# A change to a kernel

A Trainium2 kernel in raw Bass for eight cores. Each change is traced through the code before it is run; then its result is given, and at the end why.

## The inputs

From the reference program:

~~~python
D_MODEL = 1024
BATCH = 1
SEQ = 1024
DEPTH = 1
CHUNK = 64
EPS = 1e-6
SSM_HEADS = 16
SSM_HEAD_DIM = 64
SSM_WIDTH = SSM_HEADS * SSM_HEAD_DIM
SSM_GROUPS = 2
D_STATE = 128
SSM_CONV = 4
XBC_WIDTH = SSM_WIDTH + 2 * SSM_GROUPS * D_STATE
ATTN_HEADS = 16
KV_HEADS = 4
HEAD_DIM = 64
ATTN_WIDTH = ATTN_HEADS * HEAD_DIM
KV_WIDTH = KV_HEADS * HEAD_DIM
WINDOW = 128
WINDOW_CHUNKS = WINDOW // CHUNK
ROPE_DIMS = HEAD_DIM // 4
ROPE_THETA = 500000.0
MIX_WIDTH = SSM_WIDTH + ATTN_WIDTH
IN_WIDTH = SSM_WIDTH + XBC_WIDTH + SSM_HEADS + ATTN_WIDTH + 2 * KV_WIDTH
D_FF = 2816
FFN_CONV = 3
kernel_name = 'hymba_ssd_swa_sink_convglu_block'
_drawn_inputs = setup_inputs
def setup_inputs(seed: int = 0) -> dict:
    key = jax.random.key(seed)
    ks = jax.random.split(key, 20)
    f32 = jnp.float32
    x = jax.random.normal(ks[0], (BATCH, SEQ, D_MODEL), f32)
    offset = jax.random.randint(ks[1], (BATCH, 1), 0, 1024) * CHUNK
    positions = (offset + jnp.arange(SEQ)[None, :]).astype(jnp.int32)
    norm_mix = 1.0 + 0.02 * jax.random.normal(ks[2], (DEPTH, D_MODEL), f32)
    w_in = jax.random.normal(ks[3], (DEPTH, D_MODEL, IN_WIDTH), f32) * D_MODEL ** -0.5
    conv_w = jax.random.normal(ks[4], (DEPTH, SSM_CONV, XBC_WIDTH), f32) * SSM_CONV ** -0.5
    conv_b = 0.02 * jax.random.normal(ks[5], (DEPTH, XBC_WIDTH), f32)
    dt0 = jnp.exp(jax.random.uniform(ks[6], (DEPTH, SSM_HEADS), f32, np.log(1e-3), np.log(1e-1)))
    dt_bias = dt0 + jnp.log(-jnp.expm1(-dt0))
    a_log = jnp.log(jax.random.uniform(ks[7], (DEPTH, SSM_HEADS), f32, 1.0, 16.0))
    d_skip = 1.0 + 0.1 * jax.random.normal(ks[8], (DEPTH, SSM_HEADS), f32)
    ssm_norm = 1.0 + 0.02 * jax.random.normal(ks[9], (DEPTH, SSM_WIDTH), f32)
    q_norm = 1.0 + 0.02 * jax.random.normal(ks[10], (DEPTH, HEAD_DIM), f32)
    k_norm = 1.0 + 0.02 * jax.random.normal(ks[11], (DEPTH, HEAD_DIM), f32)
    sinks = 0.5 * jax.random.normal(ks[12], (DEPTH, ATTN_HEADS), f32)
    w_out = jax.random.normal(ks[13], (DEPTH, MIX_WIDTH, D_MODEL), f32) * MIX_WIDTH ** -0.5
    norm_ffn = 1.0 + 0.02 * jax.random.normal(ks[14], (DEPTH, D_MODEL), f32)
    w_ffn_in = jax.random.normal(ks[15], (DEPTH, D_MODEL, 2 * D_FF), f32) * D_MODEL ** -0.5
    ffn_conv_w = jax.random.normal(ks[16], (DEPTH, FFN_CONV, D_FF), f32) * FFN_CONV ** -0.5
    ffn_conv_b = 0.02 * jax.random.normal(ks[17], (DEPTH, D_FF), f32)
    w_ffn_out = jax.random.normal(ks[18], (DEPTH, D_FF, D_MODEL), f32) * D_FF ** -0.5
    return {'x': x, 'positions': positions, 'norm_mix': norm_mix, 'w_in': w_in,
            'conv_w': conv_w, 'conv_b': conv_b, 'dt_bias': dt_bias, 'a_log': a_log,
            'd_skip': d_skip, 'ssm_norm': ssm_norm, 'q_norm': q_norm, 'k_norm': k_norm,
            'sinks': sinks, 'w_out': w_out, 'norm_ffn': norm_ffn, 'w_ffn_in': w_ffn_in,
            'ffn_conv_w': ffn_conv_w, 'ffn_conv_b': ffn_conv_b, 'w_ffn_out': w_ffn_out}
def setup_inputs(seed=0):
    import zlib
    import numpy as np
    out = dict(_drawn_inputs(seed))
    spreads = {}
    factors = {'norm_mix': 2.829,
     'conv_b': 2.997,
     'ssm_norm': 4.523,
     'q_norm': 8.0,
     'k_norm': 8.0,
     'sinks': 8.0,
     'norm_ffn': 4.507,
     'ffn_conv_b': 6.382,
     'd_skip': 40.526}
    for name, (base, spread) in spreads.items():
        noise = np.random.default_rng([zlib.crc32(name.encode()), seed]).standard_normal(out[name].shape)
        drawn = base * np.exp(spread * noise) if base else spread * noise
        out[name] = __import__('jax').numpy.asarray(drawn.astype(out[name].dtype))
    for name, factor in factors.items():
        out[name] = (out[name] * factor).astype(out[name].dtype)
    return out
~~~

## The kernel

This version passes the check below. Parts that the changes do not touch are left out, as marked.

~~~python
from contextlib import ExitStack
import numpy as np
import concourse.bass as bass
from concourse import mybir
F32 = mybir.dt.float32
F32R = mybir.dt.float32r
I32 = mybir.dt.int32
ACT = mybir.ActivationFunctionType
ALU = mybir.AluOpType
AX = mybir.AxisListType
NCORES = 8
P = 128
L = 1024
D = 1024
NK = D // P
# ... lines 16 to 18 left out
SSM_H, SSM_P, SSM_G, STATE, SSM_CONV = 16, 64, 2, 128, 4
SSM_W = SSM_H * SSM_P
Q_H, KV_H, HD, CHUNK = 16, 4, 64, 64
# ... lines 22 to 29 left out
D_FF = 2816
NF = D_FF // P
FFN_CONV = 3
BIG = 1e30
OWN = L // NCORES
HALO = FFN_CONV - 1
NE = OWN + HALO
# ... lines 37 to 40 left out
NQ, QC0 = OWN + QPAD, L - OWN - QPAD
# ... lines 42 to 44 left out
NCHUNK = L // NCH
PRE_T = KEY0 // P
# ... lines 47 to 57 stand in the diff
    if _f < NF:
        FFN_ORDER.append(("gate", _f))
    if _f + GROUP < NF:
        FFN_ORDER.append(("value", _f + GROUP))
    if _f >= DOWN_LAG:
        FFN_ORDER.append(("down", _f - DOWN_LAG))
WINDOWS = [("k", 0), ("k", 1), ("v", 0), ("v", 1), ("C", 0), ("C", 1)] + [("q", n) for n in range(8)]
LATE_WINDOWS = [("z", n) for n in range(8)]
COLUMNS = {"k": (KEY0, NKEY), "v": (KEY0, NKEY), "C": (CC0, NC_), "q": (QC0, NQ), "z": (E0, NE)}
NPAIR = len(WINDOWS) // 2
PAIRS = (WINDOWS + LATE_WINDOWS)[::2]
BLOCKS = [("B", g) for g in range(SSM_G)] + [("x", j) for j in range(NK)]
UNITS = WINDOWS + BLOCKS + LATE_WINDOWS + [("attn", m) for m in range(NK)] + [("ssm", m) for m in range(NK)] + FFN_ORDER
# ... lines 71 to 73 left out
SPLIT = [UNIT[name] for name in BLOCKS] + [UNIT[name] for name in FFN_ORDER if name[0] != "gate"]
SPLIT_NO = {UNITS[u]: n for n, u in enumerate(SPLIT)}
NBUF = 3
def buf(n):
    return n % 2 if n < NB else (n - NB) % NBUF
# ... lines 79 to 85 left out
NVEC = _n
# ... lines 87 to 90 left out
NCST = _n
# ... lines 92 to 97 left out
class Chain:
    def __init__(self, eng, sem):
        self.eng, self.sem, self.n = eng, sem, 0
    def link(self, ins, meanwhile=lambda: None):
        ins.then_inc(self.sem, 1)
        self.n += 1
        meanwhile()
        self.eng.wait_ge(self.sem, self.n)
def over(ap, n):
    return ap.unsqueeze(1).to_broadcast([ap.shape[0], n, ap.shape[1]])
def each(ap, n):
    return ap.unsqueeze(2).to_broadcast([ap.shape[0], ap.shape[1], n])
def share(nc, ctx, *groups):
    size = lambda group: sum(-(-int(np.prod(shape[1:])) // 8) * 8 for _, shape, _ in group)
    most, out = max(size(g) for g in groups), {}
    for n, group in enumerate(groups):
        last = n == len(groups) - 1
        with ExitStack() as brief:
# ... lines 116 to 118 left out
            if last and size(group) < most:
                ctx.enter_context(nc.sbuf_tensor(f"rest_of_{group[0][0]}", [P, most - size(group)], F32))
    return out
def build():
# ... lines 123 to 133 left out
    sb = lambda name, shape, dt=F32: ctx.enter_context(nc.sbuf_tensor(name, shape, dt))
    sem = lambda name: ctx.enter_context(nc.semaphore(name))
    vec, cst = sb("vec_sb", [P, NVEC]), sb("cst_sb", [P, NCST])
# ... lines 137 to 145 left out
    xd = [sb(f"xd{n}", [P, NE]) for n in range(2)]
    CT = sb("CT", [P, SSM_G, NE])
    zy = sb("zy", [P, 2, NK, NE])
# ... lines 149 to 154 stand in the diff
    top, ntop, sink_arg, sink_exp, row_sum, inv = (sb(n, [P, 17]) for n in ("top", "ntop", "sink_arg", "sink_exp", "row_sum", "inv"))
# ... lines 156 to 161 stand in the diff
                  ("k_wide", [P, 8, HD], F32), ("craw", [P, 2, NC_], F32), ("cconv", [P, 2, NE], F32), ("rest_of_scan", [P, scan_size // 4], F32),
                  ("rest", [P, 2, NKEY], F32), ("qraw", [P, 8 * NQ], F32), ("turned", [P, 2, NKEY], F32), ("qsq", [P, 8 * NQ], F32)],
# ... lines 164 to 166 left out
    x_sb, aT, probT, ang, turns, wave, ksq, k_wide, craw, cconv, rest, qraw, turned, qsq = (
        late[n] for n in ("x_sb", "aT", "probT", "ang", "turns", "wave", "ksq", "k_wide", "craw", "cconv", "rest", "qraw", "turned", "qsq"))
# ... lines 169 to 184 stand in the diff
    x_sq = [sq.rearrange("p (k t) -> p k t", k=NK) for sq in (flat3(zy)[:, 0:NK * NCH], three["conv"][:, :, :].rearrange("p a b -> p (a b)"))]
    k_wave, q_wave = turns, rest[:, :, 0:NQ]
    first = share(nc, ctx, [("hT", [P, NK, 2, L], F32R)],
                  [(f"raw{s}", [P, D], F32) for s in range(EARLY_SLOTS, SLOTS)] + [("w_hi2", [P, D], F32R), ("w_lo2", [P, D], F32R)]
# ... lines 189 to 193 left out
    psum = lambda name, banks: ctx.enter_context(nc.psum_tensor(name, [P, banks, 512], F32))
    pa, pt, pu = psum("ps_proj", 4), psum("ps_turn", 2), psum("ps_attn", 2)
    ident, ones, upto, after, pair, half, fold = (cst[:, CST[n]] for n in ("ident", "ones", "upto", "after", "pair", "half", "fold"))
# ... lines 197 to 199 left out
    flat = lambda ap: ap.rearrange("p a b -> p (a b)")
# ... lines 201 to 216 left out
    decay_ps = pu[:, 1, 0:2 * NE]
# ... lines 218 to 228 left out
    vec_in, cst_in, pos_in, wdt_in, xe_in, out_stored = (sem(n) for n in ("vec_in", "cst_in", "pos_in", "wdt_in", "xe_in", "out_stored"))
    x_in = [sem(f"x_in{n}") for n in range(NCHUNK + 1)]
    raw_in = [sem(f"raw_in{n}") for n in range(SLOTS)]
    w_hi_done, w_lo_done, used, split_used, taken = (sem(n) for n in ("w_hi_done", "w_lo_done", "used", "split_used", "taken"))
    eps_set, x_squared, x_scaled, x_halved, x_summed, rms_done, rs_done, h_hi, h_lo, h_kept = (
        sem(n) for n in ("eps_set", "x_squared", "x_scaled", "x_halved", "x_summed", "rms_done", "rs_done", "h_hi", "h_lo", "h_kept"))
    vector_step, pool_step = sem("vector_step"), sem("pool_step")
    angles, waved = sem("angles"), sem("waved")
    k_sq, k_perm, k_ss, k_ms_done, k_widened, k_rs_turned, k_cos, k_done = (
        sem(n) for n in ("k_sq", "k_perm", "k_ss", "k_ms_done", "k_widened", "k_rs_turned", "k_cos", "k_done"))
    q_sq, q_perm, q_ss, q_ms_done, q_rs_done, q_cos, q_done = (
        sem(n) for n in ("q_sq", "q_perm", "q_ss", "q_ms_done", "q_rs_done", "q_cos", "q_done"))
    v_turned, v_done, c_conv, c_silu = (sem(n) for n in ("v_turned", "v_done", "c_conv", "c_silu"))
# ... lines 242 to 247 stand in the diff
        sem(n) for n in ("half_done", "pre_done", "conv_begun", "conv_done", "silu", "turned_x", "tile_read", "cb_mm", "st_mm", "st_copied"))
    spread_done, decay_mm, seg_done, w_exp, c_exp, W_done, Ce_done, xd_done, y_mm, y_done = (
        sem(n) for n in ("spread_done", "decay_mm", "seg_done", "w_exp", "c_exp", "W_done", "Ce_done", "xd_done", "y_mm", "y_done"))
    z_silu, gated, y_sq, e_added, e_summed, e_rms, e_rs_done, mixS_done = (
        sem(n) for n in ("z_silu", "gated", "y_sq", "e_added", "e_summed", "e_rms", "e_rs_done", "mixS_done"))
    attn_added, xn_done, xn_sq, h2_done, xn_turned, xnT_done = (
        sem(n) for n in ("attn_added", "xn_done", "xn_sq", "h2_done", "xn_turned", "xnT_done"))
    rs_turned, token_rs_done = sem("rs_turned"), sem("token_rs_done")
    h2_hi, h2_lo, value_copied, value_turned = (sem(n) for n in ("h2_hi", "h2_lo", "value_copied", "value_turned"))
    gate_read, cv_begun, cv_done, cv_silu, hidf_done, hid_hi, hid_lo, left_made, o_left, o_right = (
        sem(n) for n in ("gate_read", "cv_begun", "cv_done", "cv_silu", "hidf_done", "hid_hi", "hid_lo", "left_made", "o_left", "o_right"))
# ... lines 259 to 267 left out
    with ctx, nc.Block() as block:
        @block.sync
        def _(sp):
            def unit(u):
                if u == U_OUT:
                    sp.wait_ge(split_used, NB)
                    sp.dma_start(xe[:, :, :], xe_d).then_inc(xe_in, 16)
                if BEFORE[u] in SPLIT and slot(u) >= EARLY_SLOTS and u < U_OUT + SLOTS:
                    sp.wait_ge(split_used, NB)
# ... lines 277 to 288 left out
            sp.dma_start(cst[:, :], cst_d).then_inc(cst_in, 16)
# ... lines 290 to 302 left out
            for n in range(2):
                cols = slice(n * 512, (n + 1) * 512)
# ... lines 305 to 308 left out
        def _(act):
            def split_hi(n):
                wait_raw(act, SPLIT[n])
                if PRIOR[n] is not None:
                    act.wait_ge(split_used, PRIOR[n] + 1)
                nc.scalar.activation(w_hi[buf(n)][:, :], raw[slot(SPLIT[n])][:, :], ACT.Copy).then_inc(w_hi_done, 1)
# ... lines 315 to 336 left out
            def exps(a):
# ... lines 338 to 342 left out
                nc.scalar.activation(sink_exp[:, cs], sink_arg[:, cs], ACT.Exp).then_inc(exp_done, 1)
            def copy_probT(a):
                act.wait_ge(prob_turned, a + 1)
                n = 1 if a == 0 else 8
                nc.scalar.activation(probT[:, 0:n, :], marks[:, 0:n, :], ACT.Copy).then_inc(probT_done, 1)
# ... lines 348 to 360 left out
            def decay_exps(j):
# ... lines 362 to 364 left out
                nc.scalar.activation(W[j % 2][:, :, :, :], W[j % 2][:, :, :, :], ACT.Exp).then_inc(w_exp, 1)
                if j >= 2:
                    act.wait_ge(y_mm, j - 1)
                nc.scalar.activation(Ce[j % 2][:, :, :], two(decay_ps, NE), ACT.Exp).then_inc(c_exp, 1)
            def copy_cb(g):
                act.wait_ge(cb_mm, g + 1)
                nc.scalar.activation(cb[:, g], two(pt[:, 0, 0:2 * NE], NE), ACT.Copy).then_inc(st_copied, 1)
            def copy_state(j):
                act.wait_ge(st_mm, j + 1)
                nc.scalar.activation(S[:, j * P:(j + 1) * P], pt[:, 0, 0:STATE], ACT.Copy).then_inc(st_copied, 1)
            def conv_gate(f):
# ... lines 376 to 378 left out
                nc.scalar.activation(cv[f % 2][:, :], gate_sb[f % 2][:, HALO:], ACT.Identity, bias=one("ffn_b", f),
                                     scale=one("ffn_w", f * FFN_CONV + 2)).then_inc(cv_begun, 1)
            def silu_gate(f):
                act.wait_ge(cv_done, f + 1)
# ... lines 383 to 391 stand in the diff
                act.wait_ge(split_used, SPLIT_NO["value", max(v for v in range(NF) if VALUES[v][0] == g)] + 1)
                if g >= 2:
                    act.wait_ge(value_turned, g - 1)
                nc.scalar.activation(vsb[g % 2][:, 0:WIDTH[g]], pa[:, 2 + g % 2, 0:WIDTH[g]], ACT.Copy).then_inc(value_copied, 1)
            def copy_xnT(h):
                act.wait_ge(xn_turned, NK)
                nc.scalar.activation(xnT[:, h * 512:(h + 1) * 512], pu[:, h, :], ACT.Copy).then_inc(xnT_done, 1)
# ... lines 399 to 409 left out
            nc.scalar.activation(he[:, :, :], x_sb[:, chunk(0), :, NCH - NE:], ACT.Copy).then_inc(h_kept, 1)
# ... lines 411 to 414 left out
            act.wait_ge(taken, 1)
            nc.scalar.activation(ksq[:, :, :], kraw[:, :, :], ACT.Square).then_inc(k_sq, 1)
            for b in range(2 + NK):
# ... lines 418 to 426 left out
                if b == 1:
                    nc.scalar.activation(ea[:, :], vec[:, VEC["a_log"]], ACT.Exp)
                    act.wait_ge(dt_abs, 1)
                    nc.scalar.activation(t2[:, :, :], t2[:, :, :], ACT.Exp, scale=-1.0).then_inc(dt_exp, 1)
                    act.wait_ge(dt_one, 1)
                    nc.scalar.activation(t4[:, :, :], t3[:, :, :], ACT.Ln).then_inc(dt_ln, 1)
                    act.wait_ge(v_turned, 1)
                    nc.scalar.activation(vt[:, :, :], flat(pu[:, :, :])[:, 0:3 * KV_H * HD].rearrange("p (r c) -> p r c", r=3), ACT.Copy).then_inc(v_done, 1)
                if b == 3:
                    wait_used(act, UNIT["q", 7])
# ... lines 437 to 445 stand in the diff
                if b + 2 < NB:
                    split_hi(b + 2)
# ... lines 448 to 452 left out
            copy_state(6)
            silu_x(1 + NK)
# ... lines 455 to 463 stand in the diff
                nc.scalar.activation(zr[:, ks.start:ks.stop, :], yv[:, ks.start:ks.stop, :], ACT.Square).then_inc(y_sq, 1)
            split_hi(NB)
# ... lines 466 to 478 left out
            split_hi(NB + 4)
            copy_value(0)
            for f in range(NF):
                if f:
                    conv_gate(f)
# ... lines 484 to 505 stand in the diff
            def inverse_root(dst, src, n):
                c.link(nc.gpsimd.tensor_tensor(dst, src, power[:, 0:n], ALU.pow))
            def add_squares(ks):
                for k in ks:
                    c.link(nc.gpsimd.tensor_tensor(zr[:, 0, :], zr[:, 0, :], zr[:, k, :], ALU.add))
            def q_cosine(a):
                pool.wait_ge(taken, NPAIR)
                nc.gpsimd.tensor_tensor(by_block(qT[:, part_cols(a)], a), by_block(qraw[:, part_cols(a)], a), part_wave(a, 1), ALU.mult).then_inc(q_cos, 1)
# ... lines 514 to 520 stand in the diff
                nc.gpsimd.tensor_tensor(Ce[j % 2][:, :, :], Ce[j % 2][:, :, :], over(CT[:, g, :], 2), ALU.mult).then_inc(Ce_done, 1)
                if j + 2 < NK:
                    spread_acs(j + 2)
            def skip(j):
                pool.wait_ge(silu, j + 3)
                if j >= 2:
                    pool.wait_ge(y_done, j - 1)
# ... lines 528 to 534 stand in the diff
                    for dst, at, gain in ((k_wave, 0, "gk"), (q_wave, NKEY - NQ, "gq")):
                        nc.gpsimd.tensor_scalar(dst[:, 0], wave[:, 0, at:], one(gain + "_pair"), None, ALU.mult)
                        ins = nc.gpsimd.tensor_scalar(dst[:, 1], wave[:, 1, at:], one(gain), None, ALU.mult)
# ... lines 538 to 549 stand in the diff
                    pool.wait_ge(k_ms_done, 1)
                    inverse_root(k_rs[:, :], k_ms[:, :], 8)
                    nc.gpsimd.tensor_copy(k_wide[:, :, :], each(k_rs[:, :], HD)).then_inc(k_widened, 1)
# ... lines 553 to 568 left out
        def _(dve):
            c = Chain(dve, vector_step)
            def split_lo(n):
                dve.wait_ge(w_hi_done, n + 1)
                nc.vector.tensor_tensor(w_lo[buf(n)][:, :], raw[slot(SPLIT[n])][:, :], w_hi[buf(n)][:, :].bitcast(F32), ALU.subtract).then_inc(w_lo_done, 1)
# ... lines 574 to 585 left out
            def h_low(i, place):
                for h in range(2):
                    dve.wait_ge(h_hi, 2 * place + h + 1)
                    nc.vector.tensor_tensor(h_chunk(i, 1, k_half[h]), x_sb[:, chunk(i), k_half[h]], h_chunk(i, 0, k_half[h]).bitcast(F32), ALU.subtract).then_inc(h_lo, 1)
# ... lines 590 to 592 left out
            def take(p):
                kind, m = PAIRS[p]
                c0, cols = COLUMNS[kind]
                ps, norm = two(pair_bank(p)[:, 0:2 * cols], cols), rs_x[:, c0:c0 + cols]
                wait_used(dve, UNIT[kind, m + 1])
                if p == 0:
                    dve.wait_ge(rs_done, 1)
                if kind == "q":
                    halo = by_block(qraw[:, part_cols(0)], 0)[:, m:m + 2, :]
                    nc.vector.tensor_tensor(halo, ps[:, :, 0:QPAD], over(norm[:, 0:QPAD], 2), ALU.mult)
                    dst = qraw[:, part_at[1]:].rearrange("p (a m c) -> p m a c", a=2, m=8)[:, m:m + 2]
                    norm = norm[:, QPAD:].rearrange("p (a c) -> p a c", c=CHUNK).unsqueeze(1).to_broadcast([P, 2, 2, CHUNK])
                    src = ps[:, :, QPAD:].rearrange("p m (a c) -> p m a c", c=CHUNK)
                else:
                    dst = {"k": kraw, "v": vraw, "C": craw, "z": zr}[kind][:, m:m + 2, :]
                    src, norm = ps, over(norm, 2)
                nc.vector.tensor_tensor(dst, src, norm, ALU.mult).then_inc(taken, 1)
# ... lines 610 to 642 left out
            def c_convolve():
                dve.wait_ge(taken, 3)
                for g in range(SSM_G):
                    b = 2 + NK + g
                    c.link(nc.vector.tensor_scalar(cconv[:, g], craw[:, g, SSM_CONV:SSM_CONV + NE], tap(b, SSM_CONV - 1), one("conv_b", b), ALU.mult, ALU.add))
                    for j in range(SSM_CONV - 2, -1, -1):
                        ins = nc.vector.scalar_tensor_tensor(cconv[:, g], craw[:, g, 1 + j:1 + j + NE], tap(b, j), cconv[:, g], ALU.mult, ALU.add)
                        if j:
                            c.link(ins)
                ins.then_inc(c_conv, 1)
# ... lines 653 to 661 left out
            def probs(a):
# ... lines 663 to 666 left out
                nc.vector.tensor_tensor(prob_of[a], prob_of[a], each(inv[:, cs], P), ALU.mult).then_inc(prob_done, 1)
# ... lines 668 to 674 left out
            def decays_begin():
# ... lines 676 to 678 left out
                nc.vector.scalar_tensor_tensor(t2[:, :, :], t1[:, :, :], -1.0, t1[:, :, :], ALU.mult, ALU.max).then_inc(dt_abs, 1)
            def decays_end():
# ... lines 681 to 688 left out
                c.link(nc.vector.tensor_tensor(t4[:, :, :], t4[:, :, :], t3[:, :, :], ALU.mult))
                c.link(nc.vector.tensor_tensor(t4[:, :, :], t4[:, :, :], t2[:, :, :], ALU.mult))
                c.link(nc.vector.scalar_tensor_tensor(dt[:, :, :], t1[:, :, :], 0.0, t4[:, :, :], ALU.max, ALU.add))
                c.link(nc.vector.tensor_tensor(dt[:, :, :], dt[:, :, :], each(vec[:, VEC["valid"]], SSM_H), ALU.mult))
                c.link(nc.vector.tensor_tensor(dA[:, :, :], dt[:, :, :], over(ea[:, :], NT), ALU.mult))
                nc.vector.tensor_scalar(dA[:, :, :], dA[:, :, :], -1.0, None, ALU.mult).then_inc(dA_ready, 1)
# ... lines 695 to 703 stand in the diff
                if n:
                    dve.wait_ge(split_used, b + 1)
                else:
                    dve.wait_ge(half_done, b + 1)
                    if b:
                        dve.wait_ge(conv_done, b)
                cols = slice(n * 512, (n + 1) * 512)
                nc.vector.tensor_tensor(pre[:, SSM_CONV - 1 + cols.start:SSM_CONV - 1 + cols.stop], pa[:, n, :], rs_x[:, cols], ALU.mult).then_inc(pre_done, 1)
# ... lines 712 to 718 left out
            def read_b(g):
                dve.wait_ge(turned_x, g + 1)
                dve.wait_ge(k_cos, 1)
                nc.vector.tensor_copy(bt[:, :, g, :], tiles[:, 0:PRE_T, :]).then_inc(tile_read, 1)
# ... lines 723 to 731 left out
            def segments(j):
                dve.wait_ge(decay_mm, j + 1)
# ... lines 734 to 742 left out
            def mix_weights(j):
# ... lines 744 to 746 left out
                nc.vector.tensor_tensor(W[j % 2][:, :, :, :], W[j % 2][:, :, :, :], cb[:, g].unsqueeze(2).to_broadcast([P, 2, 2, NE]), ALU.mult).then_inc(W_done, 1)
            def y_add(j):
                dve.wait_ge(y_mm, j + 1)
                dve.wait_ge(xd_done, j + 1)
                nc.vector.tensor_tensor(yv[:, j, :], pu[:, 0, 0:NE], xd[j % 2][:, :], ALU.add).then_inc(y_done, 1)
# ... lines 752 to 757 left out
            def attn_add(m):
# ... lines 759 to 762 left out
                nc.vector.tensor_tensor(xn[:, m, :], pa[:, m % 4, 0:NE], xe[:, m, :], ALU.add).then_inc(attn_added, 1)
            def ssm_add(m):
                wait_used(dve, UNIT["ssm", m])
                c.link(nc.vector.tensor_tensor(ssm_part[m % 2][:, :], pa[:, m % 4, 0:NE], rs_e[0][:, :], ALU.mult))
                nc.vector.tensor_tensor(xn[:, m, :], ssm_part[m % 2][:, :], xn[:, m, :], ALU.add).then_inc(xn_done, 1)
            def read_gate(f):
                wait_used(dve, UNIT["gate", f])
                if f >= 2:
                    dve.wait_ge(cv_begun, f - 1)
                nc.vector.tensor_tensor(gate_sb[f % 2][:, :], pa[:, f % 2, 0:NE], rs_e[1][:, :], ALU.mult).then_inc(gate_read, 1)
# ... lines 773 to 780 left out
            def hidden(f):
                g, i = f // GROUP, f % GROUP
                dve.wait_ge(cv_silu, f + 1)
                dve.wait_ge(value_turned, g + 1)
                nc.vector.tensor_tensor(hidf[f % 2][:, :], cv[f % 2][:, :], pt[:, g % 2, i * P:(i + 1) * P], ALU.mult).then_inc(hidf_done, 1)
            def h2_low(m):
                dve.wait_ge(h2_hi, m + 1)
# ... lines 788 to 795 stand in the diff
            halve_x(1)
            h_low(1, 0)
            invert_rms(0)
            take(0)
# ... lines 800 to 819 left out
            take(6)
            invert_rms(3)
            for p in range(7, NPAIR):
                take(p)
            dve.wait_ge(rs_done, NCHUNK)
# ... lines 825 to 845 stand in the diff
                    dve.wait_ge(q_ss, 1)
                    nc.vector.tensor_scalar(q_ms[:, :], q_sums_ps, HD * EPS, None, ALU.add).then_inc(q_ms_done, 1)
# ... lines 848 to 866 left out
                    decays_begin()
# ... lines 868 to 877 stand in the diff
            dve.wait_ge(y_done, 7)
# ... lines 879 to 902 left out
            for f in range(NF):
# ... lines 904 to 906 left out
                    convolve_gate(f)
# ... lines 908 to 923 stand in the diff
            for n, (made, done) in enumerate(((left_made, o_left), (split_used, o_right))):
                cols = slice(n * 512, (n + 1) * 512)
                dve.wait_ge(made, len(SPLIT) if n else 1)
                nc.vector.scalar_tensor_tensor(o[:, cols], pu[:, n, :], token_rs[:, :], xnT[:, cols], ALU.mult, ALU.add).then_inc(done, 1)
        @block.tensor
        def _(pe):
            mm, turn = nc.tensor.matmul, nc.tensor.transpose
# ... lines 931 to 938 left out
            def windows(p):
                c0, n = COLUMNS[WINDOWS[2 * p][0]]
                if p >= 4:
                    pe.wait_ge(taken, p - 3)
# ... lines 943 to 946 left out
            def late_windows(p):
                m, i = PAIRS[p][1], p - NPAIR
                if i == 0:
                    pe.wait_ge(h_kept, 1)
                if i < 2:
                    pe.wait_ge(pre_done, 2 * NB - 1 + i)
                else:
                    pe.wait_ge(taken, p - 1)
                for n in range(2):
                    project(UNIT["z", m + n], pair_bank(p)[:, n * NE:(n + 1) * NE], lambda k: he[:, k, :])
# ... lines 957 to 965 left out
            def turn_v():
                pe.wait_ge(taken, 2)
# ... lines 968 to 973 left out
            def k_sums():
                pe.wait_ge(k_sq, 1)
                pe.wait_ge(rms_done, NCHUNK)
                for t in range(2):
                    for m in range(2):
                        at = t * 4 + m * 2
                        ins = mm(k_sums_ps[:, at:at + 2], ksq[:, m, t * P:(t + 1) * P], half, start=True, stop=True)
                ins.then_inc(k_ss, 1)
            def k_pairs():
                pe.wait_ge(v_done, 1)
                mm(pu[:, 1, :], pair, flat(kraw[:, :, :]), start=True, stop=True).then_inc(k_perm, 1)
            def turn_k_rs():
                pe.wait_ge(k_widened, 1)
                for t in range(2):
                    for m in range(2):
                        at = t * 4 + m * 2
                        ins = turn(pu[:, 0, m * NKEY + t * P:m * NKEY + (t + 1) * P], flat(k_wide[:, at:at + 2, :]), ident)
                ins.then_inc(k_rs_turned, 1)
# ... lines 992 to 997 stand in the diff
                pe.wait_ge(q_done, 1)
                for a in (1, 2):
                    for b in range(4):
                        at = stat_cols[a].start + b
                        mm(q_sums_ps[:, at:at + 5:4], qsq[:, part_at[a] + b * P:part_at[a] + (b + 1) * P], half, start=True, stop=True)
# ... lines 1003 to 1031 left out
            def values(a):
                pe.wait_ge(probT_done, a + 1)
                for s in range(2):
                    rows = slice(s * HD, (s + 1) * HD)
                    for m in range(2):
# ... lines 1037 to 1041 left out
                        for i in range(2):
                            at = (4 * m + 2 * i) * CHUNK
                            ins = mm(heads_out[rows, at:at + P], v, probT[:, 4 * s + 2 * m + i, :], start=True, stop=True)
                ins.then_inc(pv_mm, 1)
            def dt_chunk(i):
# ... lines 1047 to 1050 left out
                for k in range(NK):
                    rows = slice(k % 4 * 32, (k % 4 + 1) * 32)
                    ins = mm(pt[rows, c // 2, c % 2 * NCH:(c % 2 + 1) * NCH], wdt[:, k, :], x_sb[:, c, k, :], start=k < 4, stop=k >= 4)
                ins.then_inc(dt_mm, 1)
            def turn_dt():
                pe.wait_ge(dt_copied, 1)
# ... lines 1057 to 1069 stand in the diff
                n += SSM_H
                mm(ps[0:SSM_H, n:n + P], cols(PRE_T, PRE_T + 1), upto, start=True, stop=True)
                mm(ps[0:SSM_H, n + P:n + 2 * P], cols(PRE_T + 1, NT), upto, start=True, stop=False)
                mm(ps[0:SSM_H, n + P:n + 2 * P], cols(PRE_T, PRE_T + 1), ones, start=False, stop=True).then_inc(sums, 1)
            def block_half(b, n):
# ... lines 1075 to 1079 left out
                else:
                    pe.wait_ge(taken, 5 + n)
                for wt, part_ in PASSES:
                    if wt == "lo" and n == 0:
                        pe.wait_ge(w_lo_done, b + 1)
                    for k in range(NK):
# ... lines 1086 to 1100 stand in the diff
            def b_times_c(g):
                pe.wait_ge(tile_read, g + 1)
                pe.wait_ge(c_silu, 1)
                for t in range(2):
                    ins = mm(pt[:, 0, t * NE:(t + 1) * NE], conv[g % 2][:, KEY0 + t * P:KEY0 + (t + 1) * P], CT[:, g, :], start=True, stop=True)
# ... lines 1106 to 1112 left out
            def repeat_decays(j):
                pe.wait_ge(spread_done, j + 1)
                if j:
                    pe.wait_ge(seg_done, j)
# ... lines 1117 to 1123 stand in the diff
                pe.wait_ge(st_copied, j + 3)
                if j:
# ... lines 1126 to 1128 left out
                for h in range(2):
                    rows = slice(h * SSM_P, (h + 1) * SSM_P)
                    ps = pu[rows, 0, 0:NE]
# ... lines 1132 to 1135 left out
            def sum_tokens(n):
                pe.wait_ge(e_added, n + 1)
                mm(e_sums, ones, zr[:, 0, :], start=True, stop=True).then_inc(e_summed, 1)
            def attn_out(m):
                if m < 4:
                    pe.wait_ge(aT_done, 3)
                    pe.wait_ge(taken, len(PAIRS) - 1 + min(m, 1))
# ... lines 1143 to 1154 left out
            def turn_xn(m):
                pe.wait_ge(xn_done, m + 1)
                turn(pu[:, m // 4, (m % 4) * P:(m % 4 + 1) * P], xn[:, m, HALO:], ident).then_inc(xn_turned, 1)
            def gate(f):
# ... lines 1159 to 1163 left out
            def value(v):
# ... lines 1165 to 1182 left out
                ins.then_inc(split_used, 1)
# ... lines 1184 to 1194 left out
            def down(f):
                n_ = SPLIT_NO["down", f]
                pe.wait_ge(w_lo_done, n_ + 1)
                pe.wait_ge(hid_lo, f + 1)
                if f == 0:
                    pe.wait_ge(xnT_done, 2)
                last = f == NF - 1
# ... lines 1202 to 1208 stand in the diff
            windows(0)
# ... lines 1210 to 1222 left out
            for p in range(6, NPAIR):
                windows(p)
# ... lines 1225 to 1236 stand in the diff
                    for a in range(3):
                        q_pairs(a)
                if b in (4, 6, 8):
                    scores((b - 4) // 2)
                if b in (5, 7, 9):
# ... lines 1242 to 1248 stand in the diff
                if b >= 4:
# ... lines 1250 to 1255 stand in the diff
                    q_sums()
                if b in (5, 7, 9):
# ... lines 1258 to 1265 stand in the diff
            late_windows(NPAIR + 3)
            state(7)
# ... lines 1268 to 1296 left out
def constants():
    cst = np.zeros((P, NCST), np.float32)
# ... lines 1299 to 1312 left out
def kernel(x, positions, norm_mix, w_in, conv_w, conv_b, dt_bias, a_log, d_skip, ssm_norm, q_norm, k_norm, sinks, w_out,
# ... lines 1314 to 1324 left out
    for kind, n in UNITS:
        cols = slice(n * P, (n + 1) * P)
        if kind == "q":
            units.append(by_rows(w_in[:, Q0 + head_cols[cols]]))
        elif kind in first_col:
# ... lines 1330 to 1350 left out
    cw, cb = arr(conv_w)[0].reshape(SSM_CONV, NBX, P), arr(conv_b)[0].reshape(NBX, P)
# ... lines 1352 to 1370 left out
    cst = constants()
# ... lines 1372 to 1374 left out
    for core in range(NCORES):
# ... lines 1376 to 1387 left out
~~~

## The check

Each version is built for the chip and then run in the instruction-level simulator with its race detector on. The run must end, and the outputs must be finite and agree with the reference within bounds. A version can fail by a data race, a semaphore race, a deadlock, NaN or inf, wrong values, a read of memory that it has not written, or a refusal by the build. The simulator fills memory that was never written with NaN and refuses most reads of bytes that still belong to an earlier tile. The race detector takes semaphore waits and drains, with what follows from them, as order. Queue order serves between TensorE's matmuls and transposes, except in the row-tile case below; on another engine it does not order a compute instruction's write after an earlier compute instruction's read, whatever the distance. It also counts as data races, when nothing orders them, two engines on one PSUM bank and 32-partition quadrant, reads included; two matmuls from different row tiles of one tiling mode into one bank and quadrant; and two Pool instructions in which different Q7 cores both read or both write the same 16 partitions, the cores being counted from each operand's start partition. A wait on an engine's compute instruction covers its earlier compute instructions. Most reads of SBUF or PSUM bytes last written under another tensor's name are refused, padding included.

## Change 1, to the kernel above

~~~diff
--- before.py
+++ after.py
@@ -47,11 +47,13 @@
 NBX = 2 * SSM_G + NK
 EARLY_SLOTS = 8
 SLOTS = 18
+LOW_ROW = 32
+SPREAD = LOW_ROW + SSM_H
 GROUP = 4
 NG = -(-NF // GROUP)
 WIDTH = [min(GROUP, NF - g * GROUP) * P for g in range(NG)]
 VALUES = [(g, i) for g in range(NG) for i in range(WIDTH[g] // P)]
-DOWN_LAG = 2
+DOWN_LAG = 3
 TAIL = NF - 1 - GROUP
 FFN_ORDER = [("gate", 0)] + [("value", i) for i in range(GROUP + 1)]
 for _f in range(1, NF + DOWN_LAG):
@@ -149,6 +151,7 @@
     he, yv = zy[:, 0], zy[:, 1]
     flat3 = lambda ap: ap[:, :, :, :].rearrange("p a b c -> p (a b c)")
     token_rs = sb("token_rs", [P, 1])
+    power_one = sb("unit", [P, 1])
     eps, power = sb("eps", [P, 1]), sb("power", [P, 17])
     k_ms, k_rs, q_ms, q_rs = sb("k_ms", [P, 8]), sb("k_rs", [P, 8]), sb("q_ms", [P, 17]), sb("q_rs", [P, 17])
     nsink = sb("nsink", [P, 9])
@@ -156,6 +159,7 @@
     t1, t2, t3, t4 = (sb(f"dt_{n}", [P, NT, SSM_H]) for n in range(4))
     dt, dA, wx, ea = sb("dt_sb", [P, NT, SSM_H]), sb("dA", [P, NT, SSM_H]), sb("wx", [P, NT, SSM_H]), sb("ea", [P, SSM_H])
     nacs = sb("nacs", [P, 2, SSM_H])
+    ones_r = sb("ones_r", [P, P], F32R)
     scan_size = 2 * NT * P + 2 * 4 * NE + 2 * 2 * NE
     late = share(nc, ctx, [("x_sb", [P, NCHUNK, NK, NCH], F32)],
                  [("ang", [P, NKEY], F32), ("turns", [P, 2, NKEY], F32), ("wave", [P, 2, NKEY], F32), ("ksq", [P, 2, NKEY], F32),
@@ -169,16 +173,17 @@
     xall, W, Ce, prob = ([late[f"{n}{i}"] for i in range(2)] for n in ("xall", "W", "Ce", "prob"))
     three = share(nc, ctx,
                   [("pre", [P, SSM_CONV - 1 + L], F32), ("conv", [P, 2, L], F32), ("bt", [P, PRE_T, SSM_G, STATE], F32),
-                   ("cb", [P, SSM_G, 2, NE], F32), ("S", [P, SSM_W], F32), ("acsD0", [P, 2, NE], F32), ("acsD1", [P, 2, NE], F32),
-                   ("acsT", [SSM_H, NE], F32)],
+                   ("cb", [P, SSM_G, 2, NE], F32), ("S", [P, SSM_W], F32), ("acsD0", [P, 2, NE], F32R), ("acsD1", [P, 2, NE], F32R),
+                   ("acsT", [P, NE], F32R)],
                   [("h2", [P, NK, NE], F32), ("gate0", [P, NE], F32), ("gate1", [P, NE], F32), ("ssm_part0", [P, NE], F32),
                    ("ssm_part1", [P, NE], F32), ("cv0", [P, OWN], F32), ("cv1", [P, OWN], F32), ("hidf0", [P, OWN], F32), ("hidf1", [P, OWN], F32)]
-                  + [(f"hid{n}", [P, 2, OWN], F32R) for n in range(2)] + [("o", [P, D], F32), ("h2s", [P, NK, 2, OWN], F32R)]
+                  + [(f"hid{n}", [P, 2, OWN], F32R) for n in range(DOWN_LAG)] + [("o", [P, D], F32), ("h2s", [P, NK, 2, OWN], F32R)]
                   + [(f"vsb{n}", [P, GROUP * P], F32) for n in range(2)])
     pre, bt, cb, S, acsT, h2, o, h2s = (three[n] for n in ("pre", "bt", "cb", "S", "acsT", "h2", "o", "h2s"))
     conv = [three["conv"][:, n, :] for n in range(2)]
-    acsD, gate_sb, ssm_part, cv, hidf, hid, vsb = ([three[f"{n}{i}"] for i in range(2)]
-                                                   for n in ("acsD", "gate", "ssm_part", "cv", "hidf", "hid", "vsb"))
+    acsD, gate_sb, ssm_part, cv, hidf, vsb = ([three[f"{n}{i}"] for i in range(2)]
+                                              for n in ("acsD", "gate", "ssm_part", "cv", "hidf", "vsb"))
+    hid = [three[f"hid{i}"] for i in range(DOWN_LAG)]
     before_b = bt[:, :, :, :].rearrange("p t g n -> p (t g n)")
     kraw, vraw = (before_b[:, n * 2 * NKEY:(n + 1) * 2 * NKEY].rearrange("p (m t) -> p m t", m=2) for n in range(2))
     posi, dtT = S[:, 0:NKEY].bitcast(I32), conv[1]
@@ -242,6 +247,7 @@
     dt_mm, dt_copied, dt_turned, dt_abs, dt_exp, dt_one, dt_ln, dA_ready, sums, r_exp, acs_done = (
         sem(n) for n in ("dt_mm", "dt_copied", "dt_turned", "dt_abs", "dt_exp", "dt_one", "dt_ln", "dA_ready",
                          "sums", "r_exp", "acs_done"))
+    rest_sums, ones_set = sem("rest_sums"), sem("ones_set")
     s_mm, ntop_done, exp_done, prob_done, prob_turned, probT_done, pv_mm, aT_done = (
         sem(n) for n in ("s_mm", "ntop_done", "exp_done", "prob_done", "prob_turned", "probT_done", "pv_mm", "aT_done"))
     half_done, pre_done, conv_begun, conv_done, silu, turned_x, tile_read, cb_mm, st_mm, st_copied = (
@@ -383,9 +389,9 @@
                 nc.scalar.activation(cv[f % 2][:, :], cv[f % 2][:, :], ACT.Silu).then_inc(cv_silu, 1)
             def hidden_high(f):
                 act.wait_ge(hidf_done, f + 1)
-                if f >= 2:
-                    act.wait_ge(split_used, SPLIT_NO["down", f - 2] + 1)
-                nc.scalar.activation(hid[f % 2][:, 0], hidf[f % 2][:, :], ACT.Copy).then_inc(hid_hi, 1)
+                if f >= DOWN_LAG:
+                    act.wait_ge(split_used, SPLIT_NO["down", f - DOWN_LAG] + 1)
+                nc.scalar.activation(hid[f % DOWN_LAG][:, 0], hidf[f % 2][:, :], ACT.Copy).then_inc(hid_hi, 1)
             def h2_high(m):
                 nc.scalar.activation(h2s[:, m, 0, :], xn[:, m, HALO:], ACT.Copy, scale=one("g_ffn", m)).then_inc(h2_hi, 1)
             def copy_value(g):
@@ -437,9 +443,9 @@
                     nc.scalar.activation(qsq[:, :], qraw[:, :], ACT.Square).then_inc(q_sq, 1)
                 if b in (5, 7, 9):
                     copy_probT((b - 5) // 2)
-                if b == 1:
-                    act.wait_ge(sums, 1)
-                    nc.scalar.activation(t4[:, 0:PRE_T, :], pt[:, 1, 0:PRE_T * SSM_H].rearrange("p (t h) -> p t h", h=SSM_H), ACT.Exp).then_inc(r_exp, 1)
+                if b == 2:
+                    act.wait_ge(rest_sums, 1)
+                    nc.scalar.activation(t4[:, 0:PRE_T, :], pa[:, 2, 0:PRE_T * SSM_H].rearrange("p (t h) -> p t h", h=SSM_H), ACT.Exp).then_inc(r_exp, 1)
                 if b in (4, 6, 8):
                     exps((b - 4) // 2)
                 conv_begin(b)
@@ -455,9 +461,8 @@
             decay_exps(7)
             act.wait_ge(taken, len(PAIRS))
             nc.scalar.activation(zr, zr, ACT.Silu).then_inc(z_silu, 1)
+            copy_state(7)
             for n, ks in enumerate((range(NK - 1), range(NK - 1, NK))):
-                if n:
-                    copy_state(7)
                 act.wait_ge(gated, n + 1)
                 for k in ks:
                     gained(mixS, yv, "g_ssm", k, mixS_done)
@@ -484,22 +489,22 @@
                 if f < TAIL:
                     split_hi(SPLIT_NO["value", f + 1 + GROUP])
                 elif f == TAIL:
+                    split_hi(SPLIT_NO["down", f - 2])
+                else:
                     split_hi(SPLIT_NO["down", f - 1])
-                elif f < NF - 1:
-                    split_hi(SPLIT_NO["down", f])
                 if (f + 1) % GROUP == 0 and f + 1 < NF:
                     copy_value((f + 1) // GROUP)
                 if f == 2:
                     act.wait_ge(rs_turned, 1)
                     nc.scalar.activation(token_rs[:, :], rs_ps[:, 0:1], ACT.Copy).then_inc(token_rs_done, 1)
                 silu_gate(f)
-                if f and f < TAIL:
-                    split_hi(SPLIT_NO["down", f - 1])
+                if 2 <= f < TAIL:
+                    split_hi(SPLIT_NO["down", f - 2])
                 hidden_high(f)
                 if f == TAIL:
+                    split_hi(SPLIT_NO["down", f - 1])
+                if f == NF - 1:
                     split_hi(SPLIT_NO["down", f])
-                if f == NF - 2:
-                    split_hi(SPLIT_NO["down", f + 1])
         @block.gpsimd
         def _(pool):
             c = Chain(pool, pool_step)
@@ -514,7 +519,7 @@
             def spread_acs(j):
                 if j >= 2:
                     pool.wait_ge(decay_mm, j - 1)
-                nc.gpsimd.tensor_tensor(acsD[j % 2][0:SSM_H, :, :], over(acsT[:, :], 2), each(cst[0:SSM_H, 2 * j:2 * j + 2], NE), ALU.mult).then_inc(spread_done, 1)
+                nc.gpsimd.tensor_tensor(acsD[j % 2][0:SPREAD, :, :], over(acsT[0:SPREAD, :].bitcast(F32), 2), each(fold[0:SPREAD, 2 * j:2 * j + 2], NE), ALU.mult).then_inc(spread_done, 1)
             def scan_step(j):
                 g = j // (NK // SSM_G)
                 pool.wait_ge(c_exp, j + 1)
@@ -528,7 +533,8 @@
                 nc.gpsimd.tensor_scalar(xd[j % 2][:, :], conv[j % 2][:, E0:], one("dskip", j), None, ALU.mult).then_inc(xd_done, 1)
             c.link(nc.gpsimd.memset(power[:, :], -0.5))
             for n in range(2):
-                c.link(nc.gpsimd.memset(acsD[n][:, :, :], 0.0))
+                c.link(nc.gpsimd.memset(acsD[n][:, :, :].bitcast(F32), 0.0))
+            c.link(nc.gpsimd.memset(acsT[:, :].bitcast(F32), 0.0))
             for b in range(2 + NK):
                 if b == 1:
                     pool.wait_ge(waved, 1)
@@ -538,12 +544,12 @@
                     c.link(ins)
                     nc.gpsimd.tensor_tensor(kT[:, :, :], kraw[:, :, :], over(k_wave[:, 1, :], 2), ALU.mult).then_inc(k_cos, 1)
                 if b == 2:
+                    for a in range(3):
+                        q_cosine(a)
+                if b == 3:
                     pool.wait_ge(acs_done, 1)
                     spread_acs(0)
                     spread_acs(1)
-                if b == 3:
-                    for a in range(3):
-                        q_cosine(a)
                 if b >= 3:
                     scan_step(b - 3)
                 if b == 0:
@@ -695,9 +701,12 @@
             def decay_sums():
                 at = PRE_T * SSM_H
                 dve.wait_ge(r_exp, 1)
-                nc.vector.tensor_scalar(nacs[:, :, :], pt[:, 1, at:at + 2 * SSM_H].rearrange("p (t h) -> p t h", h=SSM_H), -1.0, None, ALU.mult)
+                dve.wait_ge(sums, 1)
+                nc.vector.tensor_scalar(nacs[:, :, :], pa[:, 2, at:at + 2 * SSM_H].rearrange("p (t h) -> p t h", h=SSM_H), -1.0, None, ALU.mult)
                 at += 2 * SSM_H + 2 * P - NE
-                nc.vector.tensor_copy(acsT[:, :], pt[0:SSM_H, 1, at:at + NE]).then_inc(acs_done, 1)
+                acs = pa[0:SSM_H, 2, at:at + NE]
+                c.link(nc.vector.tensor_copy(acsT[0:SSM_H, :], acs))
+                nc.vector.tensor_tensor(acsT[LOW_ROW:SPREAD, :], acs, acsT[0:SSM_H, :].bitcast(F32), ALU.subtract).then_inc(acs_done, 1)
                 nc.vector.tensor_copy(wx[:, PRE_T:, :], dt[:, PRE_T:, :])
                 c.link(nc.vector.tensor_tensor(wx[:, 0:PRE_T, :], t4[:, 0:PRE_T, :], dt[:, 0:PRE_T, :], ALU.mult))
             def take_half(b, n):
@@ -788,8 +797,10 @@
                 nc.vector.tensor_tensor(h2s[:, m, 1, :], h2[:, m, HALO:], h2s[:, m, 0, :].bitcast(F32), ALU.subtract).then_inc(h2_lo, 1)
             def hidden_low(f):
                 dve.wait_ge(hid_hi, f + 1)
-                nc.vector.tensor_tensor(hid[f % 2][:, 1], hidf[f % 2][:, :], hid[f % 2][:, 0].bitcast(F32), ALU.subtract).then_inc(hid_lo, 1)
+                nc.vector.tensor_tensor(hid[f % DOWN_LAG][:, 1], hidf[f % 2][:, :], hid[f % DOWN_LAG][:, 0].bitcast(F32), ALU.subtract).then_inc(hid_lo, 1)
             nc.vector.memset(eps[:, :], EPS).then_inc(eps_set, 1)
+            c.link(nc.vector.memset(power_one[:, :], 1.0))
+            nc.vector.tensor_copy(ones_r[:, :], power_one[:, :].to_broadcast([P, P])).then_inc(ones_set, 1)
             scale_x(0)
             halve_x(0)
             scale_x(1)
@@ -825,21 +836,21 @@
             dve.wait_ge(dt_mm, NCHUNK)
             nc.vector.tensor_tensor(dtT, flat(pt[:, :, :]), rs_x[:, :], ALU.mult).then_inc(dt_copied, 1)
             for b in range(2 + NK):
+                if b == 3:
+                    decay_sums()
                 take_half(b, 0)
                 if b == 1:
+                    c_convolve()
                     decays_end()
-                    c_convolve()
                 if b == 2:
                     k_finish()
                 if b == 3:
                     for a in range(3):
                         q_finish(a)
-                if b == 1:
-                    decay_sums()
-                take_half(b, 1)
                 if b == 0:
                     dve.wait_ge(k_ss, 1)
                     nc.vector.tensor_scalar(k_ms[:, :], k_sums_ps, 1.0 / HD, EPS, ALU.mult, ALU.add).then_inc(k_ms_done, 1)
+                take_half(b, 1)
                 if b in (1, 2):
                     read_b(b - 1)
                 if b == 3:
@@ -868,10 +879,10 @@
                 if b + 2 < NB:
                     split_lo(b + 2)
             take(NPAIR)
+            take(NPAIR + 1)
             segments(7)
-            take(NPAIR + 1)
+            y_add(6)
             mix_weights(7)
-            y_add(6)
             take(NPAIR + 2)
             read_x(7)
             take(NPAIR + 3)
@@ -908,16 +919,16 @@
                 if f < TAIL:
                     split_lo(SPLIT_NO["value", f + 1 + GROUP])
                 elif f == TAIL:
+                    split_lo(SPLIT_NO["down", f - 2])
+                else:
                     split_lo(SPLIT_NO["down", f - 1])
-                elif f < NF - 1:
+                hidden(f)
+                if 2 <= f < TAIL:
+                    split_lo(SPLIT_NO["down", f - 2])
+                if f == TAIL:
+                    split_lo(SPLIT_NO["down", f - 1])
+                if f == NF - 1:
                     split_lo(SPLIT_NO["down", f])
-                hidden(f)
-                if f and f < TAIL:
-                    split_lo(SPLIT_NO["down", f - 1])
-                if f == TAIL:
-                    split_lo(SPLIT_NO["down", f])
-                if f == NF - 2:
-                    split_lo(SPLIT_NO["down", f + 1])
             hidden_low(NF - 1)
             dve.wait_ge(token_rs_done, 1)
             dve.wait_ge(xnT_done, 2)
@@ -992,6 +1003,7 @@
             def q_pairs(a):
                 pe.wait_ge(taken, NPAIR)
                 pe.wait_ge(k_done, 1)
+                pe.wait_ge(acs_done, 1)
                 mm(pair_ps[a], pair, qraw[:, part_cols(a)], start=True, stop=True).then_inc(q_perm, 1)
             def q_sums():
                 pe.wait_ge(q_sq, 1)
@@ -1057,13 +1069,18 @@
                 for t in range(NT):
                     ins = mm(pt[:, 0, t * SSM_H:(t + 1) * SSM_H], dtT[:, t * P:(t + 1) * P], fold, start=True, stop=True)
                 ins.then_inc(dt_turned, 1)
-            def sum_decays():
+            def sum_decays(part):
                 cols = lambda t0, t1: dA[:, t0:t1, :].rearrange("p t h -> p (t h)")
-                ps, n = pt[:, 1, :], PRE_T * SSM_H
-                pe.wait_ge(dA_ready, 1)
-                mm(ps[:, 0:n], after, cols(0, PRE_T), start=True, stop=False)
-                for t in range(1, PRE_T):
-                    mm(ps[:, 0:n - t * SSM_H], ones, cols(t, PRE_T), start=False, stop=t == PRE_T - 1)
+                ps, n = pa[:, 2, :], PRE_T * SSM_H
+                if not part:
+                    pe.wait_ge(dA_ready, 1)
+                    pe.wait_ge(taken, NPAIR)
+                    mm(ps[:, 0:n], after, cols(0, PRE_T), start=True, stop=False)
+                    for t in range(1, PRE_T):
+                        ins = mm(ps[:, 0:n - t * SSM_H], ones, cols(t, PRE_T), start=False, stop=t == PRE_T - 1)
+                    ins.then_inc(rest_sums, 1)
+                    return
+                pe.wait_ge(r_exp, 1)
                 mm(ps[:, n:n + 2 * SSM_H], upto, cols(PRE_T, NT), start=True, stop=False)
                 n += SSM_H
                 mm(ps[:, n:n + SSM_H], ones, cols(PRE_T, PRE_T + 1), start=False, stop=True)
@@ -1086,15 +1103,12 @@
                         ins = mm(pa[:, n, :], weights[wt][:, k * P:(k + 1) * P], hT[:, k, part_, n * 512:(n + 1) * 512],
                                  start=k == 0 and wt == "hi" and part_ == 0, stop=k == NK - 1 and wt == "lo")
                 ins.then_inc(split_used if n else half_done, 1)
-                if (b, n) == (1, 1):
-                    sum_decays()
             def turn_block(b):
                 pe.wait_ge(silu, b + 1)
                 if b:
                     pe.wait_ge(st_copied, b)
                 else:
-                    pe.wait_ge(acs_done, 1)
-                    pe.wait_ge(r_exp, 1)
+                    pe.wait_ge(dt_abs, 1)
                 for t in range(PRE_T if b < 2 else NT):
                     ins = turn(tiles[:, t, :], conv[b % 2][:, t * P:(t + 1) * P], ident)
                 ins.then_inc(turned_x, 1)
@@ -1117,7 +1131,8 @@
                     pe.wait_ge(c_exp, j)
                 else:
                     pe.wait_ge(k_done, 1)
-                mm(decay_ps, ones, flat(acsD[j % 2][:, :, :]), start=True, stop=True).then_inc(decay_mm, 1)
+                    pe.wait_ge(ones_set, 1)
+                mm(decay_ps, ones_r[:, :], flat(acsD[j % 2][:, :, :]), start=True, stop=True).then_inc(decay_mm, 1)
             def scan_out(j):
                 pe.wait_ge(W_done, j + 1)
                 pe.wait_ge(Ce_done, j + 1)
@@ -1202,7 +1217,7 @@
                 parts = [(n, o_) for n in range(3) for o_ in range(2)]
                 for n, o_ in sorted(parts, key=lambda part_: part_[1]) if last else parts:
                     tok, w = ((0, w_hi), (0, w_lo), (1, w_hi))[n]
-                    ins = mm(pu[:, o_, :], hid[f % 2][:, tok], w[buf(n_)][:, o_ * 512:(o_ + 1) * 512], start=f == 0 and n == 0, stop=last and n == 2)
+                    ins = mm(pu[:, o_, :], hid[f % DOWN_LAG][:, tok], w[buf(n_)][:, o_ * 512:(o_ + 1) * 512], start=f == 0 and n == 0, stop=last and n == 2)
                     if last and n == 2 and o_ == 0:
                         ins.then_inc(left_made, 1)
                 ins.then_inc(split_used, 1)
@@ -1225,12 +1240,16 @@
             pe.wait_ge(h_lo, 2 * NCHUNK)
             for b in range(2 + NK):
                 block_half(b, 0)
+                if b == 0:
+                    k_sums()
                 if b == 1:
                     turn_v()
                 if b == 2:
                     turn_k_rs()
                 if b in (2, 3):
                     b_times_c(b - 2)
+                if b == 2:
+                    sum_decays(0)
                 if b >= 4:
                     state(b - 4)
                 if b == 3:
@@ -1242,7 +1261,6 @@
                     turn_probs((b - 5) // 2)
                 block_half(b, 1)
                 if b == 0:
-                    k_sums()
                     turn_dt()
                 if b == 1:
                     k_pairs()
@@ -1250,6 +1268,8 @@
                     scan_out(b - 4)
                 if b >= 1:
                     turn_block(b - 1)
+                if b == 2:
+                    sum_decays(1)
                 if b >= 3:
                     repeat_decays(b - 3)
                 if b == 3:
@@ -1258,8 +1278,8 @@
                     values((b - 5) // 2)
             late_windows(NPAIR)
             state(6)
+            late_windows(NPAIR + 1)
             repeat_decays(7)
-            late_windows(NPAIR + 1)
             scan_out(6)
             late_windows(NPAIR + 2)
             turn_block(9)
~~~

### Trace

1. The hunks in order.
- Constants: `LOW_ROW = 32`, `SPREAD = 48`, `DOWN_LAG` 2 to 3.
- New SBUF tiles `unit` and `ones_r`. `acsD` becomes F32R, `acsT` becomes `[P, NE]` F32R, and `hid` gets three slots.
- New semaphores `rest_sums` and `ones_set`.
- ACT: `hidden_high` uses three slots, the `r_exp` work moves to b=2 and bank `pa[:, 2]`, `copy_state(7)` moves earlier, and the down splits are rescheduled.
- Pool: `spread_acs` covers 48 rows, `acsT` gets a memset, and `q_cosine` swaps places with the spreads.
- DVE: `decay_sums` writes high and low rows and moves to the head of b=3. `c_convolve`, the k mean and the tail steps move.
- PE: `sum_decays` splits in two, `q_pairs` waits `acs_done`, `turn_block(0)` waits `dt_abs`, `k_sums` moves earlier, the decay matmul uses `ones_r`, and the late order changes.

2. Space in `three`. The first group in floats is 1032+2048+1536+520+1024+264+264+136 = 6824. The second is 1040+544+512+768+1024+2048+1024 = 6960, against 6704 before. The maximum grows by 136 floats (544 bytes), `ones_r` adds 512 bytes, and `unit` is small. The full total cannot be formed from the printed lines, and growth is about 1.1 KiB. The shifted `vsb` now lies over `S`, `acsD` and `acsT`. Its first write waits for a value matmul, which lies beyond the whole scan on PE, so the old readers are finished.

3. Are all 48 rows of `acsT` written before `spread_acs` reads them? Pool clears all 128 rows through `c.link`. DVE writes rows 0:16 by `tensor_copy`, links, then writes rows 32:48 and raises `acs_done`. Rows 16:32 keep the zeros. The DVE writes follow Pool's memset, because the waits on `k_widened` and its successors reach DVE only after Pool's opening memsets. Start partitions 0 and 32 are quadrant starts, and the subtract has one PSUM input and one SBUF input.

4. Does `fold[0:SPREAD, 2j:2j+2]` select the right rows? `dt_chunk` stores partial sums in row groups of 32 and `turn_dt` adds them with `fold`, so `fold[r, h]` must be one at r = h and r = 32+h. For j=0 the columns are heads 0 and 1, and for j=7 heads 14 and 15. The product places high rows h and low rows 32+h, and an all-ones matmul adds them. High plus rounded low keeps the value close to fp32, so no coarse rounding enters the exponent.

5. Decay matmul operands: `ones_r` is written by a `tensor_copy` with F32R output, after a linked memset of `unit`. PE waits `ones_set` at j=0, which covers later j. `acsD` rows 48:128 were cleared through a float32 bitcast, under the same tensor name, so no NaN is read. Does the build object to an F32R operand partly written as float32 zeros? Zero has the same bits in both forms. The Trainium skill does not say whether such a producer is examined, so this is a residual risk rather than a finding.

6. Bank `pa[:, 2]`. The window pairs rotate over four banks: `windows(p)` for p≥4 waits `taken` p-3. Pair 6 uses bank 2 last, and `sum_decays(0)` waits `taken` 7. The columns used end at 96+32+256 = 384 of 512. Part 0 raises `rest_sums`, ACT reads and raises `r_exp`, and part 1 waits `r_exp` before writing. DVE waits both `r_exp` and `sums`. `q_pairs` waits `acs_done`, which also covers the earlier `nacs` read. Part 1's `start=True` clears bits over the bank as the Trainium skill's PSUM page states, but the part 0 group is complete and already read.

7. Can b=1 to b=3 deadlock? DVE b=1 runs `c_convolve`, which needs only `taken` 3, then `decays_end`, raising `dA_ready`. PE b=2 runs half 0, `turn_k_rs`, `b_times_c(0)` and part 0. ACT b=2 waits `rest_sums`. PE continues to half (2,1), `turn_block(1)`, then part 1. DVE b=3 then waits `sums`, with `conv_done` 3 already made in b=2. PE half (3,0) does not need that DVE wait, and `q_pairs` comes later. Pool b=3 waits `acs_done`. The position of `c_silu` on ACT is left out; it must precede the b=2 wait, and nothing printed places it later.

8. `turn_block(0)` drops its waits on `acs_done` and `r_exp`. The sums have left `pt[:, 1]`, so what remains in `pt` is the dt read. `turn_dt` waited `dt_copied`, and `decays_begin` ends in `dt_abs` after consuming the turned dt. `t4` is rewritten by ACT only after `rest_sums`, hence after `dA_ready`.

9. `k_sums` now precedes half (0,1), losing its `taken` 6 wait. Half (0,0) waits `taken` 5, covering banks 0 and 3. The placement of `k_sums_ps` is left out. PE raises `k_ss` before half (0,1), so DVE's earlier mean read before `take_half(0,1)` is satisfied. In Pool b=2, `q_cosine` needs `taken` 7 and the `q_wave` made on Pool in b=1, linked there.

10. FFN order with lag 3. After v0 to v4 come v5, v6, v7, d0, v8, d1, up to v21, d14, then d15 to d21. ACT issues v5 at f=0, v6 at f=1, v7 and d0 at f=2, v21 and d14 at f=16, d15 and d16 at f=17, d17 at f=18, d20 and d21 at f=21. DVE issues the same list. At f=21, d20 waits for d17 used and d21 waits for d18 used; PE reaches both with hidden 17 and 18 finished. At f=2 d0's buffer waits for v6, which PE runs in unit f=2.

11. `hid[f % 3]`: f=3 reuses slot 0, and ACT waits for down 0. DVE's low write waits `hid_hi`, which follows that wait. The last, f=21, uses slot 0 after down 18. `hidf` keeps two slots; DVE's `hidden_low(f-1)` wait covers ACT's read of f-2. PE's turns of values are in omitted lines.

12. The tail. PE runs `late_windows(7)`, `state(6)`, `late_windows(8)`, `repeat_decays(7)`, `scan_out(6)`. DVE takes pairs 7 and 8, then `segments(7)`, `y_add(6)`, `mix_weights(7)`. `scan_out(6)` needs only W and Ce of 6, so `y_add(6)` is reachable. ACT's `decay_exps(7)` needs `seg_done` and `y_mm` 7. `copy_state(7)` needs `state(7)`, which needs `read_x(7)` but not `gated`. No cycle appears.

13. The printed lines close most ordering questions. The riskiest new access is the reuse of `pa[:, 2]` for the decay sums, closed by `taken` 7, `r_exp`, `sums` and `acs_done`. The F32R decay operand with bitcast zeros is the main residual build risk. A pass is forecast.

Verdict before the run: it passes the check (chance of passing: 71 in 100).

### Result

The version passed the check. It also gave the right result on a Trainium2 chip.

## Why change 1 passed

A near version failed with a data race:

~~~text
PsumBankConflict: PSUM bank conflict (core 0): PE WRITE(ps_proj) and the earlier Activation READ(ps_proj) both use PSUM bank 2, partitions 0-31, and nothing orders them: the earlier instruction is Activation instruction #38 and engine PE is only synchronized with Activation instructions through #37.
Prior Instruction I-366 : ACT Activation out=[dt.float32@dt_3_set:[[128, 128], [1, 96]]] in=[dt.float32@ps_proj_set+1024:[[2048, 128], [1, 96]], 0, 1, 0] func=ActivationFunctionType.Exp  update:S[r_exp]++1
[cut]
~~~

From that version to this one:

~~~diff
--- before.py
+++ after.py
@@ -1081,4 +1081,5 @@
                     ins.then_inc(rest_sums, 1)
                     return
+                pe.wait_ge(r_exp, 1)
                 mm(ps[:, n:n + 2 * SSM_H], upto, cols(PRE_T, NT), start=True, stop=False)
                 n += SSM_H
~~~

The easiest place to break is the split of `sum_decays` across one PSUM bank. Part 0 writes `pa[:, 2, :]` and raises `rest_sums`. ACT's Exp then reads 96 columns of that bank into `t4` and raises `r_exp`. Part 1 writes the same bank again, starting with the `upto` matmul at column 96. The columns are disjoint, but the check states the rule: two engines on one bank and 32-partition quadrant must be ordered, reads included.

The near version lacks only `pe.wait_ge(r_exp, 1)` before that matmul. Its message names the Exp (I-366, offset 1024, which is bank 2 of 512 columns, `update:S[r_exp]++1`) as Activation #38, with PE synchronized only through #37. The PE instruction is cut; likely it is part 1's first matmul. The waits in between, such as `turn_block(1)`'s `silu`, evidently did not reach #38.

In this version the added wait orders the Exp before every part 1 write. DVE waits for both `r_exp` and `sums` before reading, and `q_pairs` waits for `acs_done`. Before part 0, `taken` at `NPAIR` covers the last window pair in bank 2.

The Trainium skill's PSUM page says such overlaps can return wrong data on the chip. The near version there is not run.

The trace in hindsight. The forecast was right. Step 6 decided it: it followed `rest_sums`, `r_exp`, `sums` and `acs_done` over `pa[:, 2]`, and step 13 named that reuse as the riskiest access.

Step 10 is false at "d0's buffer waits for v6". The split order there is v5, v6, v7, d0 and `NBUF = 3`, so the previous user of d0's buffer is v5, three places back, just as the same step gives d17 for d20.

Step 12 is false at two places. `scan_out(6)` does not need only W and Ce of 6: it also waits for `st_copied` 9 (`j + 3`), which ACT's `copy_state(6)` completes. `decay_exps(7)` waits for `y_mm` 6 (`j - 1`), not 7. Neither slip makes a cycle: PE runs `state(6)` before `scan_out(6)`, and ACT runs `copy_state(6)` before `decay_exps(7)`.

The pass settles step 5's doubt about a build refusal of F32R tiles cleared through a float32 view, and the formerly unformed space total of step 2. Among the steps resting in part on left-out lines are 3 (DVE's path to `k_widened`), 4 (the contents of `fold`), 6 (`pair_bank`), 7 (`c_silu`), 8 (the read in `decays_begin`), 9 (`k_sums_ps`), 11 (value turns) and 12 (the rest of the waits in `scan_out` and `decay_exps`).

To carry over. When a group of matmuls is split so that another engine reads the first part's result, check that the second part waits for that read if it writes the same PSUM bank and quadrant, even at other columns.
